# A change to a kernel

A Trainium2 kernel in raw Bass. Each change is traced through the code before it is run; then its result is given, and at the end why.

## The inputs

From the reference program:

~~~python
D_MODEL = 1024
BATCH = 1
SEQ = 256
DEPTH = 1
M_HEADS = 4
M_DQK = 128
M_DV = 128
M_CHUNK = 64
CONV_W = 4
F_HEADS = 8
F_DH = 64
Q_BLOCK = 128
N_EXPERTS = 32
TOP_K = 4
D_FF = D_MODEL
SWIGLU_ALPHA = 1.702
SWIGLU_LIMIT = 7.0
MOE_BLOCK = 256
DN_ALPHA = (2.0 * DEPTH) ** 0.25
DN_BETA = (8.0 * DEPTH) ** -0.25
LN_EPS = 1e-5
M_W = M_HEADS * M_DV
F_W = F_HEADS * F_DH
MQK_W = 2 * M_HEADS * M_DQK
MQK_OFF = 0
MV_OFF = MQK_OFF + MQK_W
MO_OFF = MV_OFF + M_W
MI_OFF = MO_OFF + M_W
MF_OFF = MI_OFF + M_HEADS
FQ_OFF = MF_OFF + M_HEADS
FK_OFF = FQ_OFF + F_W
FV_OFF = FK_OFF + F_W
FF_OFF = FV_OFF + F_W
GM_OFF = FF_OFF + F_HEADS
GF_OFF = GM_OFF + D_MODEL
IN_COLS = GF_OFF + D_MODEL
SPLIT_IDX = (MV_OFF, MO_OFF, MI_OFF, MF_OFF, FQ_OFF, FK_OFF, FV_OFF, FF_OFF, GM_OFF, GF_OFF)
kernel_name = "hybrid_mlstm_fox_moe_deepnorm"
_drawn_inputs = setup_inputs
def setup_inputs(seed: int = 0) -> dict:
    key = jax.random.key(seed)
    ks = jax.random.split(key, 20)
    L, D, E, F = DEPTH, D_MODEL, N_EXPERTS, D_FF
    def nrm(k, shape, scale):
        return jax.random.normal(k, shape, jnp.float32) * scale
    col_scale = np.ones((IN_COLS,), np.float32)
    col_scale[MV_OFF:MV_OFF + M_W] = DN_BETA
    col_scale[FV_OFF:FV_OFF + F_W] = DN_BETA
    b_off = np.zeros((IN_COLS,), np.float32)
    b_off[MF_OFF:MF_OFF + M_HEADS] = np.linspace(3.0, 6.0, M_HEADS)
    b_off[FF_OFF:FF_OFF + F_HEADS] = np.linspace(1.0, 5.0, F_HEADS)
    x = nrm(ks[0], (BATCH, SEQ, D), 1.0)
    w_in = nrm(ks[1], (L, D, IN_COLS), D ** -0.5) * jnp.asarray(col_scale)
    b_in = nrm(ks[2], (L, IN_COLS), 0.02) + jnp.asarray(b_off)
    m_conv_w = nrm(ks[3], (L, CONV_W, MQK_W), CONV_W ** -0.5)
    m_conv_b = nrm(ks[4], (L, MQK_W), 0.02)
    m_norm_g = 1.0 + nrm(ks[5], (L, M_W), 0.02)
    w_bm = nrm(ks[6], (L, M_W, D), DN_BETA * M_W ** -0.5)
    w_bf = nrm(ks[7], (L, F_W, D), DN_BETA * F_W ** -0.5)
    w_o = nrm(ks[8], (L, D, D), DN_BETA * D ** -0.5)
    ln1_g = 1.0 + nrm(ks[9], (L, D), 0.02)
    ln1_b = nrm(ks[10], (L, D), 0.02)
    w_router = nrm(ks[11], (L, D, E), D ** -0.5)
    b_router = nrm(ks[12], (L, E), 0.01)
    w_gu = nrm(ks[13], (L, E, D, 2 * F), DN_BETA * D ** -0.5)
    b_gu = nrm(ks[14], (L, E, 2 * F), 0.02)
    w_dn = nrm(ks[15], (L, E, F, D), DN_BETA * F ** -0.5)
    b_dn = nrm(ks[16], (L, E, D), 0.02)
    ln2_g = 1.0 + nrm(ks[17], (L, D), 0.02)
    ln2_b = nrm(ks[18], (L, D), 0.02)
    return {"x": x, "w_in": w_in, "b_in": b_in, "m_conv_w": m_conv_w, "m_conv_b": m_conv_b,
            "m_norm_g": m_norm_g, "w_bm": w_bm, "w_bf": w_bf, "w_o": w_o,
            "ln1_g": ln1_g, "ln1_b": ln1_b, "w_router": w_router, "b_router": b_router,
            "w_gu": w_gu, "b_gu": b_gu, "w_dn": w_dn, "b_dn": b_dn,
            "ln2_g": ln2_g, "ln2_b": ln2_b}
def setup_inputs(seed=0):
    import zlib
    import numpy as np
    out = dict(_drawn_inputs(seed))
    spreads = {}
    factors = {'m_conv_b': 8.0,
     'm_norm_g': 31.057,
     'b_router': 6.943,
     'b_gu': 8.0,
     'b_dn': 6.31,
     'ln2_g': 23.808,
     'ln2_b': 24.01,
     'w_bf': 3.361}
    for name, (base, spread) in spreads.items():
        noise = np.random.default_rng([zlib.crc32(name.encode()), seed]).standard_normal(out[name].shape)
        drawn = base * np.exp(spread * noise) if base else spread * noise
        out[name] = __import__('jax').numpy.asarray(drawn.astype(out[name].dtype))
    for name, factor in factors.items():
        out[name] = (out[name] * factor).astype(out[name].dtype)
    return out
~~~

## The kernel

This version passes the check below. Parts that the changes do not touch are left out, as marked.

~~~python
from contextlib import ExitStack
import concourse.bass as bass
from concourse import mybir
F32 = mybir.dt.float32
BF16 = mybir.dt.bfloat16
F32R = mybir.dt.float32r
I32 = mybir.dt.int32
U32 = mybir.dt.uint32
ALU = mybir.AluOpType
ACT = mybir.ActivationFunctionType
AX = mybir.AxisListType
P = 128
D = 1024
T = 256
TT = T // P
KC = D // P
M_HEADS, M_D = 4, 128
F_HEADS, F_D = 8, 64
CONV_W = 4
E = 32
TOP_K = 4
D_FF = 1024
SLOTS = 64
MAX_ITEMS = T * TOP_K // SLOTS + E - 1
ITEMS = MAX_ITEMS + 1
ALPHA = 2.0 ** 0.25
LN_EPS = 1e-5
SW_ALPHA, SW_LIMIT = 1.702, 7.0
NEG = -1e30
MQK, MV, MO, MI, MF, FQ, FK, FV, FF, GM, GF = 0, 1024, 1536, 2048, 2052, 2056, 2568, 3080, 3592, 3600, 4624
GROUPS = [MQK, MQK + 512, MV, FQ, FK, FV, MO, GM, GM + 512, GF, GF + 512]
TOKEN_MAJOR = {2, 5}
W_BM, W_BF, W_O0, W_O1 = 11, 12, 13, 14
RAW_REGIONS = 3
REGIONS = 6
RWORDS = KC * 512
ARENA = 21660
SLOT_WORDS = 2 * D_FF
RING = 2 * REGIONS
GU_SLOTS = KC
SPLITS = 4
TAIL = ["Y0", "Y1", "Y2", "O0", "Y3", "O1", "Y4", "O2", "Y5", "O3", "Y6", "Y7", "O4", "O5", "O6", "O7"]
TAIL_AT = 4 * len(GROUPS)
N_SPLIT = TAIL_AT + len(TAIL)
BLOCK_UNIT, BLOCK_BANK = [], []
# ... lines 46 to 52 left out
def tail_unit(name):
    return TAIL_AT + TAIL.index(name)
def last_unit(n):
    return 4 * n + 3 if n < 11 else tail_unit({W_BM: "Y7", W_BF: "Y7", W_O0: "O3", W_O1: "O7"}[n])
UNITS = [(1, [2 * u, 2 * u + 1]) for u in range(4)] + [(0, [0, 1, 2, 3]), (0, [4, 5, 6, 7])]
STEPS = [
# ... lines 59 to 61 left out
PARAM_ROWS = dict(mqk=0, mo=8, fq=12, fk=16, gm=20, gf=28, cw=36, cb=68, ng=76)
N_PARAM = 80
def build(nc, x, w_in, b_in, m_conv_w, m_conv_b, m_norm_g, w_bm, w_bf, w_o, ln1_g, ln1_b,
          w_router, b_router, w_gu, b_gu, w_dn, b_dn, ln2_g, ln2_b, out):
    with ExitStack() as ctx:
        def sb(name, shape, dt=F32):
            return ctx.enter_context(nc.sbuf_tensor(name, shape, dt))
        def sem(name):
            return ctx.enter_context(nc.semaphore(name))
        bank = [ctx.enter_context(nc.psum_tensor(f"bank{b}", [P, 512], F32)) for b in range(8)]
        with ExitStack() as early:
            early.enter_context(nc.sbuf_tensor("below_split", [P, RAW_REGIONS * RWORDS], F32))
            split = early.enter_context(nc.sbuf_tensor("split", [P, (REGIONS - RAW_REGIONS) * RWORDS], F32R))
            heads_split = early.enter_context(nc.sbuf_tensor("heads_split", [P, 5120], F32R))
# ... lines 76 to 78 left out
        def parts(words, n, t):
            w = n * t
            return [words[:, k * w:(k + 1) * w].rearrange("p (b t) -> p b t", t=t) for k in range(2)]
        x_hi, x_lo = parts(split[:, 0:2 * KC * T], KC, T)
        y_hi, y_lo = x_hi, x_lo
        w_split = [split[:, 2 * KC * T + 2 * KC * P * k:2 * KC * T + 2 * KC * P * (k + 1)] for k in range(SPLITS)]
        hm_hi, hm_lo = parts(heads_split[:, 0:2048], 4, T)
        hf_hi, hf_lo = parts(heads_split[:, 3072:5120], 4, T)
        def region(n):
            at_ = (n % RAW_REGIONS) * RWORDS
            return ring[:, at_:at_ + RWORDS]
        def raw_pieces(k):
            if k < TAIL_AT:
                g, q = k // 4, k % 4
                w = region(g).rearrange("p (c n) -> p c n", n=512)
                return g, [w[:, 2 * q:2 * q + 2, :] if g in TOKEN_MAJOR else w[:, :, q * P:(q + 1) * P]]
            kind, f = TAIL[k - TAIL_AT][0], int(TAIL[k - TAIL_AT][1])
            if kind == "Y":
                return W_BF, [region(n).rearrange("p (c n) -> p c n", n=D)[:, :, f * P:(f + 1) * P] for n in (W_BM, W_BF)]
            n = W_O0 + f // 4
            return n, [region(n).rearrange("p (c n) -> p c n", n=D)[:, f % 4, :]]
        def split_pieces(k, part):
            w = w_split[k % SPLITS][:, part * KC * P:(part + 1) * KC * P]
            if k < TAIL_AT and k // 4 in TOKEN_MAJOR:
                return [w.rearrange("p (c n) -> p c n", n=512)]
            if k < TAIL_AT:
                return [w.rearrange("p (c n) -> p c n", n=P)]
            if TAIL[k - TAIL_AT][0] == "Y":
                return [w[:, b * 512:(b + 1) * 512].rearrange("p (c n) -> p c n", n=P) for b in range(2)]
            return [w]
# ... lines 109 to 120 left out
        param = sb("param", [P, N_PARAM])
        gbias = sb("gbias", [P, 1])
        wr = sb("wr", [P, KC, E])
        def take(words):
            at[0] += words
            return arena[:, at[0] - words:at[0]]
# ... lines 127 to 133 left out
        gm = take(2048).rearrange("p (b t) -> p b t", t=T)
        gf = take(2048).rearrange("p (b t) -> p b t", t=T)
        mo = take(1024).rearrange("p (b t) -> p b t", t=T)
        hmT = mo
# ... lines 138 to 144 left out
        PT = pt_words.rearrange("p (u n) -> p u n", n=512)
# ... lines 146 to 166 left out
        hstat = small[:, 128:128 + 16]
        hrstd = small[:, 144:152]
        rden = small[:, 152:160]
        bn6 = small[:, 160:160 + 24]
        lstat = small[:, 184:184 + 4]
        lrstd = small[:, 188:190]
        colT = take(TT * 64).rearrange("p (a r) -> p a r", a=TT)
# ... lines 174 to 220 left out
        x_in = sem("x_in"); wg_in = sem("wg_in"); par_in = sem("par_in"); gb_in = sem("gb_in")
        bias_in = sem("bias_in"); vb_in = sem("vb_in"); wr_in = sem("wr_in"); br_in = sem("br_in")
        ln1_in = sem("ln1_in"); ln2_in = sem("ln2_in")
        blk_in = [sem(f"blk_in{n}") for n in range(15)]
        hi_sb = sem("hi_sb"); lo_sb = sem("lo_sb"); unit_used = sem("unit_used")
        slot_in = [sem(f"slot_in{k}") for k in range(RING)]
        out_done = sem("out_done")
# ... lines 228 to 238 left out
        proj_sb = sem("proj_sb"); logexp = sem("logexp"); z_sb = sem("z_sb"); rows_sb = sem("rows_sb")
        col_sb = sem("col_sb"); em_sb = sem("em_sb"); conv_sb = sem("conv_sb"); csig = sem("csig")
        max_sb = sem("max_sb"); exp_sb = sem("exp_sb"); prob_sb = sem("prob_sb"); PT_sb = sem("PT_sb")
        hf_sb = sem("hf_sb"); dec_sb = sem("dec_sb"); ptm_sb = sem("ptm_sb"); num_sb = sem("num_sb")
        hvar = sem("hvar"); hstd = sem("hstd"); hn_sb = sem("hn_sb"); gates_sig = sem("gates_sig"); hm_sb = sem("hm_sb")
        y_sb = sem("y_sb"); var1 = sem("var1"); std1 = sem("std1"); h1_sb = sem("h1_sb")
        hT_v = sem("hT_v"); hT_a = sem("hT_a"); lgmax = sem("lgmax"); gexp_sb = sem("gexp_sb")
        mask_sb = sem("mask_sb"); nb_sb = sem("nb_sb"); gpg_sb = sem("gpg_sb"); gpgT_sb = sem("gpgT_sb"); own_sb = sem("own_sb")
# ... lines 247 to 251 left out
        var2 = sem("var2"); std2 = sem("std2"); fin_sb = sem("fin_sb")
        def chunks(w):
            return w.rearrange("(c p) n -> p c n", p=P)
        def rows(v):
            return v.rearrange("(r p) -> r p", p=P)
        win = w_in[0]
# ... lines 258 to 260 left out
        def _(sp):
            for tt in range(TT):
                sp.dma_start(h[:, tt, :], x[0, tt * P:(tt + 1) * P, :]).then_inc(x_in, 16)
            def load_block(n):
                if n < 11:
                    sp.dma_start(region(n).rearrange("p (c n) -> p c n", n=512),
                                 chunks(win[:, GROUPS[n]:GROUPS[n] + 512])).then_inc(blk_in[n], 16)
                else:
                    src = {W_BM: w_bm[0], W_BF: w_bf[0], W_O0: w_o[0][0:512, :], W_O1: w_o[0][512:D, :]}[n]
                    sp.dma_start(region(n).rearrange("p (c n) -> p c n", n=D), chunks(src)).then_inc(blk_in[n], 16)
            load_block(0)
            sp.wait_ge(wg_zero, 1)
            for dst, src, n in ((0, MF, 4), (32, FF, 8), (64, MI, 4)):
                sp.dma_start(wg[:, :, dst:dst + n], chunks(win[:, src:src + n])).then_inc(wg_in, 16)
                sp.dma_start(gbias[dst:dst + n, :], bin_[src:src + n].rearrange("(p a) -> p a", a=1)).then_inc(gb_in, 16)
            for name, src in (("mqk", bin_[MQK:MQK + 1024]), ("mo", bin_[MO:MO + 512]), ("fq", bin_[FQ:FQ + 1024]),
                              ("gm", bin_[GM:GM + 2048]), ("cw", m_conv_w[0].rearrange("j n -> (j n)")),
                              ("cb", m_conv_b[0]), ("ng", m_norm_g[0])):
                r = PARAM_ROWS[name]
                src = rows(src)
                sp.dma_start(param_raw[r:r + src.shape[0], :], src).then_inc(par_in, 16)
            load_block(1)
            load_block(2)
# ... lines 284 to 286 left out
            for tt in range(TT):
                sp.dma_start(vm[:, tt, :, 0:M_D], bin_[MV:MV + 512].rearrange("(a h d) -> a h d", a=1, h=M_HEADS)
                             .to_broadcast([P, M_HEADS, M_D])).then_inc(vb_in, 16)
                sp.dma_start(fv[:, tt, :], bin_[FV:FV + 512].rearrange("(a n) -> a n", a=1)
                             .to_broadcast([P, 512])).then_inc(vb_in, 16)
            sp.dma_start(wr[:, :, :], chunks(w_router[0])).then_inc(wr_in, 16)
            def load_when_split(n):
                sp.wait_ge(lo_sb, last_unit(n - RAW_REGIONS) + 1)
                load_block(n)
            for n in range(3, W_O1):
                load_when_split(n)
            sp.wait_ge(N_ps, M_HEADS)
            sp.wait_ge(V_ps, 4)
            sp.dma_start(br, b_router[0:1, :].to_broadcast([P, E])).then_inc(br_in, 16)
            load_when_split(W_O1)
            def load_slot(k, e):
                if k < GU_SLOTS:
                    src = w_gu[0, e, k * P:(k + 1) * P, :] if isinstance(e, int) else \
                        w_gu[0][bass.ds(e, 1), k * P:(k + 1) * P, :].rearrange("a p n -> p (a n)")
                    sp.dma_start(slot[k], src).then_inc(slot_in[k], 16)
                else:
                    f0 = (k - GU_SLOTS) * 2 * P
                    src = chunks(w_dn[0, e, f0:f0 + 2 * P, :]) if isinstance(e, int) else \
                        w_dn[0][bass.ds(e, 1), f0:f0 + 2 * P, :].rearrange("a (c p) n -> p (a c) n", p=P)
                    sp.dma_start(slot[k].rearrange("p (c n) -> p c n", n=D), src).then_inc(slot_in[k], 16)
            for n in (W_BF, W_O0):
                sp.wait_ge(lo_sb, last_unit(n) + 1)
# ... lines 314 to 340 left out
            def link(ins):
                count[0] += 1
                ins.then_inc(pool_chain, 1)
                pool.wait_ge(pool_chain, count[0])
# ... lines 345 to 400 left out
        def _(pe):
            def transposes(src, banks, done, idn=ident):
                for g in range(4):
                    for c in range(2):
                        for tt in range(TT):
                            last = pe.transpose(bank[banks[g]][:, (c * TT + tt) * P:(c * TT + tt + 1) * P],
                                                src[:, tt, (2 * g + c) * P:(2 * g + c + 1) * P], idn[:, :])
                    last.then_inc(done, 1)
# ... lines 409 to 413 left out
            def product(out, stationary, moving, start, stop):
                (s_hi, s_lo), (m_hi, m_lo) = stationary, moving
                pe.matmul(out, s_hi, m_hi, start=start, stop=False)
                pe.matmul(out, s_hi, m_lo, start=False, stop=False)
                return pe.matmul(out, s_lo, m_hi, start=False, stop=stop)
            state = {"unit": 0}
            def project(g, q):
# ... lines 421 to 432 left out
                else:
                    n = BLOCK_UNIT.index(k)
                    before = [m for m in range(n) if BLOCK_BANK[m] == BLOCK_BANK[n]]
                    if before and before[-1] < 8:
                        pe.wait_ge(u_sb, before[-1] + 1)
                    elif before:
                        pe.wait_ge(proj_sb, before[-1] - 7)
                    for c in range(KC):
                        last = product(bank[BLOCK_BANK[n]][:, 0:T], [p[:, c, :] for p in w],
# ... lines 442 to 451 left out
            for k in range(2, 24):
                project(k // 4, k % 4)
                if k == 8:
                    pe.wait_ge(rows_sb, 1)
                    pe.wait_ge(par_sb, 1)
                    for tt in range(TT):
                        last = pe.transpose(bank[3][:, tt * P:(tt + 1) * P], rowpack[:, tt * P:(tt + 1) * P], ident[:, :])
                    last.then_inc(col_ps, 1)
            def scores(u):
                tt, heads = UNITS[u]
                if u == 0:
                    pe.wait_ge(proj_sb, 12)
                    pe.wait_ge(rows_sb, 1)
                    pe.wait_ge(consts, 2)
                    pe.wait_ge(col_sb, 1)
                if u >= 2:
                    pe.wait_ge(exp_sb, u - 1)
                n = (tt + 1) * P
                for j, hd in enumerate(heads):
                    o = bank[2 + u % 2][:, j * n:(j + 1) * n]
                    pe.matmul(o, fqT[:, hd // 2, tt * P:(tt + 1) * P], fkz[:, hd, 0:n], start=True, stop=False)
                    pe.matmul(o, sel[:, hd, :], rowF[:, 0:n], start=False, stop=False)
                    last = pe.matmul(o[:, n - P:n], identb[:, :], maskS[:, :], start=False, stop=True)
                last.then_inc(S_ps, 1)
            def turn(u):
                pe.wait_ge(prob_sb, u + 1)
                if u >= 2:
                    pe.wait_ge(PT_sb, u - 1)
                for j in range(4):
                    last = pe.transpose(bank[4 + u % 2][:, j * P:(j + 1) * P], pr[:, u % 2, j * P:(j + 1) * P], ident[:, :])
                last.then_inc(T_ps, 1)
# ... lines 483 to 509 left out
            def numerators(hd):
                pe.wait_ge(ptm_sb, hd + 1)
                if hd == 0:
                    pe.wait_ge(PT_sb, 6)
                if hd >= 2:
                    pe.wait_ge(num_sb, hd - 1)
                o = bank[4 + hd % 2]
                w = ptm[:, hd % 2, :]
                pe.matmul(o[:, 0:M_D + 1], w[:, 0:P], vm[:, 0, hd, :], start=True, stop=True)
                pe.matmul(o[:, T:T + M_D + 1], w[:, P:T], vm[:, 0, hd, :], start=True, stop=False)
                pe.matmul(o[:, T:T + M_D + 1], w[:, T:T + P], vm[:, 1, hd, :], start=False, stop=True).then_inc(N_ps, 1)
            kinds = {"S": scores, "T": turn, "V": values, "B": decay, "N": numerators}
            for k, steps in enumerate(STEPS):
                for s in steps:
                    kinds[s[0]](int(s[1]))
                if k == 18:
                    pe.wait_ge(hn_sb, 1)
                    for b in range(2):
                        for j in range(2):
                            for tt in range(TT):
                                last = pe.transpose(bank[2 + b][:, (j * TT + tt) * P:(j * TT + tt + 1) * P],
                                                    hml[:, tt, 2 * b + j, :], ident[:, :])
                        last.then_inc(hm_ps, 1)
                project(6 + k // 4, k % 4)
            def branches(f):
                k = tail_unit(f"Y{f}")
                if f == 0:
                    pe.wait_ge(hm_lo_sb, 2)
                    pe.wait_ge(hf_lo_sb, 1)
                    pe.wait_ge(num_sb, 4)
# ... lines 540 to 548 left out
            def mix(c, tt, j):
                w = [split_pieces(tail_unit(f"O{c}"), part)[0][:, j * 512:(j + 1) * 512] for part in range(2)]
                return product(bank[2 * tt + j][:, :], [y[:, c, tt * P:(tt + 1) * P] for y in (y_hi, y_lo)], w,
                               c == 0, c == KC - 1)
            def mix_both(c):
                if c == 0:
                    pe.wait_ge(proj_sb, 32)
                    pe.wait_ge(hm_sb, 2)
                pe.wait_ge(lo_sb, tail_unit(f"O{c}") + 1)
                pe.wait_ge(y_sb, c + 1)
                for tt in range(TT):
                    for j in range(2):
                        last = mix(c, tt, j)
                last.then_inc(unit_used, 1)
# ... lines 563 to 586 left out
            def open_sums(tt):
                for j in range(2):
                    pe.matmul(bank[4 + 2 * tt + j][:, :], aident[:, :], h[:, tt, j * 512:(j + 1) * 512],
                              start=True, stop=False, skip_group_check=True)
# ... lines 591 to 615 left out
            def gather():
                for c in range(KC):
                    for tt in range(TT):
                        last = pe.matmul(bank[3][:, c * SLOTS:(c + 1) * SLOTS], h[:, tt, c * P:(c + 1) * P],
                                         pick[:, tt, :], start=(tt == 0), stop=(tt == TT - 1))
                last.then_inc(xg_ps, 1)
            def scatter():
                for tt in range(TT):
                    for j in range(2):
                        last = pe.matmul(bank[4 + 2 * tt + j][:, :], gatedT[64 * j:64 * j + 64, tt, :],
                                         ydn[64 * j:64 * j + 64, :], start=False, stop=False, skip_group_check=True)
                last.then_inc(scat_ps, 1)
# ... lines 628 to 679 left out
        def _(sc):
            count = [0]
            def link(ins):
                count[0] += 1
                ins.then_inc(a_chain, 1)
                sc.wait_ge(a_chain, count[0])
            def split_high(k):
                n, pieces = raw_pieces(k)
                if k in (0, TAIL_AT) or raw_pieces(k - 1)[0] != n:
                    sc.wait_ge(blk_in[n], 16)
                    if n == W_BF:
                        sc.wait_ge(blk_in[W_BM], 16)
                if k >= SPLITS:
                    sc.wait_ge(unit_used, k - SPLITS + 1)
                for src, dst in zip(pieces, split_pieces(k, 0)):
                    last = sc.copy(dst, src)
                last.then_inc(hi_sb, 1)
            for g in range(4):
                sc.wait_ge(xT_ps, g + 1)
                sc.copy(x_hi[:, 2 * g:2 * g + 2, :], bank[4 + g][:, :].rearrange("p (c t) -> p c t", t=T)).then_inc(x_hi_sb, 1)
            for k in range(2):
                split_high(k)
            for g in range(4):
                sc.wait_ge(x_lo_sb, g + 1)
                sc.copy(hT[:, 2 * g:2 * g + 2, :], bank[4 + g][:, :].rearrange("p (c t) -> p c t", t=T)).then_inc(xT_a, 1)
            for k in range(2, SPLITS):
                split_high(k)
            def conv_sigmoid(b):
                sc.wait_ge(conv_sb, b + 1)
                if b >= 2:
                    sc.wait_ge(qk_sb, b - 1)
                sc.activation(sg_c[:, b % 2, :], cv[:, b % 2, :], ACT.Sigmoid).then_inc(csig, 1)
# ... lines 712 to 733 left out
            def softmax_exp(u):
                tt, heads = UNITS[u]
                n = (tt + 1) * P
                sc.wait_ge(max_sb, u + 1)
                if u >= 2:
                    sc.wait_ge(T_ps, u - 1)
                for j in range(len(heads)):
                    last = sc.activation(pr[:, u % 2, j * n:(j + 1) * n], bank[2 + u % 2][:, j * n:(j + 1) * n], ACT.Exp,
                                         bias=negmax[:, 4 * u + j:4 * u + j + 1],
                                         accum_out=rsum[:, 4 * u + j:4 * u + j + 1])
                last.then_inc(exp_sb, 1)
            def decay_exp(hd):
                sc.wait_ge(B_ps, hd + 1)
                if hd >= 2:
                    sc.wait_ge(ptm_sb, hd - 1)
                for s, (o, n) in enumerate(((0, T), (T, P))):
                    sc.activation(dec[:, hd % 2, o:o + n], bank[2][:, o:o + n], ACT.Exp,
                                  bias=colT[:, s, hd:hd + 1]).then_inc(dec_sb, 1)
            def open_gate(g, blocks):
                sc.wait_ge(proj_sb, blocks)
                sc.activation(g, g, ACT.Sigmoid).then_inc(gates_sig, 1)
            for k, steps in enumerate(STEPS):
                for s in steps:
                    if s[0] == "S":
                        softmax_exp(int(s[1]))
                    if s[0] == "B":
                        decay_exp(int(s[1]))
                split_high(24 + k + SPLITS)
                if k == 12:
                    open_gate(mo, 16)
                if k == 13:
                    open_gate(gm[:, 0:4, :], 24)
                if k == 14:
                    sc.wait_ge(hf_sb, 4)
                    sc.copy(hf_hi, hfT).then_inc(hf_hi_sb, 1)
                if k == 15:
                    sc.wait_ge(hvar, 1)
                    sc.activation(hrstd, hrstd, ACT.Sqrt).then_inc(hstd, 1)
                if k == 16:
                    open_gate(gm[:, 4:8, :], 24)
                if k == 17:
                    open_gate(gf[:, 0:4, :], 28)
            for b in range(2):
                sc.wait_ge(hm_sb, b + 1)
                sc.copy(hm_hi[:, 2 * b:2 * b + 2, :], hmT[:, 2 * b:2 * b + 2, :]).then_inc(hm_hi_sb, 1)
            open_gate(gf[:, 4:8, :], 32)
            for k in range(TAIL_AT + SPLITS, N_SPLIT):
                split_high(k)
            for tt in range(TT):
                sc.wait_ge(var1, tt + 1)
                sc.activation(lrstd[:, tt:tt + 1], lrstd[:, tt:tt + 1], ACT.Sqrt).then_inc(std1, 1)
            for tt in range(TT):
                sc.wait_ge(hT_ps, 2 * tt + 2)
                sc.copy(hT[:, 4:8, tt * P:(tt + 1) * P], bank[5 + 2 * tt][:, :].rearrange("p (c t) -> p c t", t=P)).then_inc(hT_a, 1)
            for tt in range(TT):
                sc.wait_ge(lgmax, tt + 1)
# ... lines 790 to 792 left out
            def take_tokens():
                sc.copy(xgT, bank[3][:, :].rearrange("p (c s) -> p c s", s=SLOTS)).then_inc(xg_sb, 1)
            sc.wait_ge(xg_ps, 1)
            take_tokens()
            with sc.Fori(0, n) as i:
# ... lines 798 to 801 left out
                sc.wait_ge(tr_ps, i + 1)
                sc.copy(gatedT, bank[1][:, 0:T].rearrange("p (a t) -> p a t", a=TT)).then_inc(gatedT_sb, 1)
                sc.wait_ge(released, i * RING + RING)
                sc.copy(ydn, bank[2][:, :]).then_inc(ydn_sb, 1)
# ... lines 806 to 808 left out
        def _(v):
            count = [0]
            def link(ins):
                count[0] += 1
                ins.then_inc(v_chain, 1)
                v.wait_ge(v_chain, count[0])
            def split_low(k):
                v.wait_ge(hi_sb, k + 1)
                for src, hi, lo in zip(raw_pieces(k)[1], split_pieces(k, 0), split_pieces(k, 1)):
                    last = v.tensor_tensor(lo, src, hi.bitcast(F32), ALU.subtract)
                last.then_inc(lo_sb, 1)
# ... lines 820 to 828 left out
            def gate_inputs():
                v.wait_ge(gate_ps, 1)
                v.wait_ge(gb_in, 48)
                link(v.tensor_scalar(z, bank[2][0:64, 0:T], gbias[0:64, :], None, ALU.add))
                v.scalar_tensor_tensor(out=ln1p, in0=z, scalar=-1.0, in1=z, op0=ALU.mult, op1=ALU.min).then_inc(z_sb, 1)
                v.tensor_scalar(gate_in[0:4, :], bank[2][64:68, 0:T], gbias[64:68, :], None, ALU.add)
            def gate_rows():
                v.wait_ge(logexp, 1)
                link(v.scalar_tensor_tensor(out=logf, in0=z, scalar=0.0, in1=ln1p, op0=ALU.min, op1=ALU.subtract))
                v.wait_ge(consts, 2)
                link(v.tensor_tensor_scan(z, ones256, logf, 0.0, ALU.mult, ALU.add))
                link(v.tensor_tensor(rowpack[0:4, :], gate_in[0:4, :], z[0:4, :], ALU.subtract))
                link(v.tensor_tensor_scan(ln1p[0:4, :], rowpack[0:4, :], rowpack[0:4, :], 0.0, ALU.max, ALU.max))
                v.tensor_scalar(rowM[0:4, :], ln1p[0:4, :], -1.0, None, ALU.mult)
                v.scalar_tensor_tensor(out=rowpack[32:36, :], in0=z[0:4, :], scalar=-1.0, in1=ln1p[0:4, :],
                                       op0=ALU.mult, op1=ALU.subtract)
                v.tensor_scalar(rowF[0:8, :], z[32:40, :], -1.0, None, ALU.mult).then_inc(rows_sb, 1)
# ... lines 846 to 859 left out
            def silu(b):
                v.wait_ge(csig, b + 1)
                v.scalar_tensor_tensor(out=qk[:, b, :], in0=cv[:, b % 2, :], scalar=1.0 if b < 4 else M_D ** -0.5,
                                       in1=sg_c[:, b % 2, :], op0=ALU.mult, op1=ALU.mult).then_inc(qk_sb, 1)
# ... lines 864 to 872 left out
            silu(7)
            for k in range(8, 24):
                v.wait_ge(unit_used, k + 1)
                split_low(k + SPLITS)
                if k == 9:
                    v.wait_ge(col_ps, 1)
                    v.tensor_copy(colT, bank[3][:, 0:TT * P].rearrange("p (a r) -> p a r", a=TT)[:, :, 0:64]).then_inc(col_sb, 1)
                b = k % 4
                if k == 11:
                    v.wait_ge(vb_in, 64)
                    for tt in range(TT):
                        v.tensor_tensor(vm[:, tt, :, 0:M_D], bank[6 + tt][:, :].rearrange("p (h d) -> p h d", h=M_HEADS),
                                        vm[:, tt, :, 0:M_D], ALU.add).then_inc(proj_sb, 1)
                elif 12 <= k < 16:
                    v.tensor_scalar(fqT[:, b, :], bank[b % 2][:, 0:T], param[:, 12 + b:13 + b], F_D ** -0.5,
                                    ALU.add, ALU.mult).then_inc(proj_sb, 1)
                elif 16 <= k < 20:
                    for j in range(2):
                        r = slice(64 * j, 64 * j + 64)
                        last = v.tensor_scalar(fkz[r, 2 * b + j, :], bank[b % 2][r, 0:T], param[r, 16 + b:17 + b], None, ALU.add)
                    last.then_inc(proj_sb, 1)
                elif k == 23:
                    for tt in range(TT):
                        v.tensor_tensor(fv[:, tt, :], bank[6 + tt][:, :], fv[:, tt, :], ALU.add).then_inc(proj_sb, 1)
            def row_max(u):
                tt, heads = UNITS[u]
                k = len(heads)
                v.wait_ge(S_ps, u + 1)
                link(v.tensor_reduce(negmax[:, 4 * u:4 * u + k],
                                     bank[2 + u % 2][:, :].rearrange("p (k n) -> p k n", k=k), AX.X, ALU.max))
                v.tensor_scalar(negmax[:, 4 * u:4 * u + k], negmax[:, 4 * u:4 * u + k], -1.0, None, ALU.mult).then_inc(max_sb, 1)
            def normalise(u):
                tt, heads = UNITS[u]
                k = len(heads)
                v.wait_ge(exp_sb, u + 1)
                r = rrec[:, 4 * u:4 * u + k]
                link(v.reciprocal(r, rsum[:, 4 * u:4 * u + k]))
                pp = pr[:, u % 2, :].rearrange("p (k n) -> p k n", k=k)
                v.tensor_tensor(pp, pp, r.unsqueeze(2).to_broadcast([P, k, 512 // k]), ALU.mult).then_inc(prob_sb, 1)
            def take_turned(u):
                v.wait_ge(T_ps, u + 1)
                if u == 0:
                    v.wait_ge(bias3_done, 1)
                v.tensor_copy(PT[:, u, :], bank[4 + u % 2][:, :]).then_inc(PT_sb, 1)
            def take_values(pair):
                v.wait_ge(V_ps, pair + 1)
                v.tensor_copy(hfT[:, pair, :], bank[6 + pair % 2][:, 0:T]).then_inc(hf_sb, 1)
            def weigh(hd):
                v.wait_ge(dec_sb, 2 * hd + 2)
                if hd >= 2:
                    v.wait_ge(N_ps, hd - 1)
                v.tensor_tensor(ptm[:, hd % 2, :], bank[3][:, 0:384], dec[:, hd % 2, :], ALU.mult).then_inc(ptm_sb, 1)
            def divide(hd):
# ... lines 926 to 940 left out
                for tt in range(TT):
                    link(v.bn_stats(bn6[:, 6 * tt:6 * tt + 6], hml[:, tt, hd, :]))
                    k = 2 * (tt * M_HEADS + hd)
                    v.bn_aggr(hstat[:, k:k + 2], bn6[:, 6 * tt:6 * tt + 6])
            after = {0: [], 1: ["n0"], 2: ["n1"], 3: ["n2"], 4: ["n3"], 5: ["n4"], 6: ["n5"], 7: ["w0"], 8: ["w1"],
                     10: ["w2"], 12: ["w3"]}
            kinds = {"S": row_max, "T": take_turned, "V": take_values, "N": divide, "n": normalise, "w": weigh}
            dest = [mo[:, b, :] for b in range(4)] + [gm[:, b, :] for b in range(8)] + [gf[:, b, :] for b in range(8)]
            pcol = [8 + b for b in range(4)] + [20 + b for b in range(8)] + [28 + b for b in range(8)]
            for k, steps in enumerate(STEPS):
                for s in after.get(k, []) + [s for s in steps if s[0] != "B"]:
                    kinds[s[0]](int(s[1]))
                v.wait_ge(unit_used, 24 + k + 1)
                v.tensor_scalar(dest[k], bank[k % 2][:, 0:T], param[:, pcol[k]:pcol[k] + 1], None, ALU.add).then_inc(proj_sb, 1)
                split_low(24 + k + SPLITS)
                if k == 13:
                    v.wait_ge(proj_sb, 26)
                    v.tensor_scalar(hrstd, hstat.rearrange("p (k s) -> p k s", s=2)[:, :, 1], LN_EPS, None, ALU.add).then_inc(hvar, 1)
                if k == 15:
                    v.wait_ge(hstd, 1)
                    link(v.reciprocal(hrstd, hrstd))
                    for tt in range(TT):
                        for hd in range(M_HEADS):
                            j = tt * M_HEADS + hd
                            last = v.tensor_scalar(hml[:, tt, hd, :], hml[:, tt, hd, :], hstat[:, 2 * j:2 * j + 1],
                                                   hrstd[:, j:j + 1], ALU.subtract, ALU.mult)
                    last.then_inc(hn_sb, 1)
                if k == 16:
                    v.wait_ge(hf_hi_sb, 1)
                    v.tensor_tensor(hf_lo, hfT, hf_hi.bitcast(F32), ALU.subtract).then_inc(hf_lo_sb, 1)
                if k == 18:
                    v.wait_ge(gates_sig, 1)
                    for b in range(2):
                        v.wait_ge(hm_ps, b + 1)
                        for hd in (2 * b, 2 * b + 1):
                            ng = PARAM_ROWS["ng"] + hd
                            last = v.scalar_tensor_tensor(out=hmT[:, hd, :], in0=bank[2 + b][:, (hd % 2) * T:(hd % 2 + 1) * T],
                                                          scalar=param[:, ng:ng + 1], in1=mo[:, hd, :],
                                                          op0=ALU.mult, op1=ALU.mult)
                        last.then_inc(hm_sb, 1)
            def merge(f):
                v.wait_ge(unit_used, tail_unit(f"Y{f}") + 1)
                v.wait_ge(gates_sig, 5 if f >= 4 else 4)
                v.tensor_tensor(gm[:, f, :], bank[4 + f % 2][:, 0:T], gm[:, f, :], ALU.mult)
                link(v.tensor_tensor(gf[:, f, :], bank[6 + f % 2][:, 0:T], gf[:, f, :], ALU.mult))
                link(v.tensor_tensor(gm[:, f, :], gm[:, f, :], gf[:, f, :], ALU.add))
                link(v.tensor_copy(y_hi[:, f, :], gm[:, f, :]))
                v.tensor_tensor(y_lo[:, f, :], gm[:, f, :], y_hi[:, f, :].bitcast(F32), ALU.subtract).then_inc(y_sb, 1)
            for b in range(2):
                v.wait_ge(hm_hi_sb, b + 1)
                v.tensor_tensor(hm_lo[:, 2 * b:2 * b + 2, :], hmT[:, 2 * b:2 * b + 2, :],
                                hm_hi[:, 2 * b:2 * b + 2, :].bitcast(F32), ALU.subtract).then_inc(hm_lo_sb, 1)
            for t, name in enumerate(TAIL):
                if name[0] == "Y":
                    merge(int(name[1]))
                if t + SPLITS < len(TAIL):
                    split_low(TAIL_AT + t + SPLITS)
            def statistics(src, tt):
                for j in range(2):
                    last = v.bn_stats(bn6[:, 12 * tt + 6 * j:12 * tt + 6 * j + 6], src(j))
                link(last)
                link(v.bn_aggr(lstat[:, 2 * tt:2 * tt + 2], bn6[:, 12 * tt:12 * tt + 12]))
            var = lstat.rearrange("p (k s) -> p k s", s=2)[:, :, 1]
            for tt in range(TT):
# ... lines 1005 to 1010 left out
                link(v.bn_aggr(lstat[:, 2 * tt:2 * tt + 2], bn6[:, 12 * tt:12 * tt + 12]))
                v.tensor_scalar(lrstd[:, tt:tt + 1], lstat[:, 2 * tt + 1:2 * tt + 2], LN_EPS, None, ALU.add).then_inc(var1, 1)
                if tt == 0:
                    v.wait_ge(ln1_in, 32)
# ... lines 1015 to 1072 left out
            def pick_tokens(i):
                for tt in range(TT):
                    last = v.tensor_scalar(pick[:, tt, :], iota_slot, local[:, tt, bass.ds(i, 1)], None, ALU.is_equal)
                last.then_inc(pick_sb, 1)
            def gate_tokens(i):
                for tt in range(TT):
                    for j in range(2):
                        last = v.tensor_scalar(gated[:, tt, 64 * j:64 * j + 64], iota_slot, local[:, tt, bass.ds(i, 1)],
                                               igate[:, tt, bass.ds(i, 1)], ALU.is_equal, ALU.mult)
                last.then_inc(gated_sb, 1)
            def select_bias(i):
                v.tensor_scalar(selb, ones_b[0:96, 0:SLOTS], own[0:96, bass.ds(i, 1)], None, ALU.mult).then_inc(selb_sb, 1)
# ... lines 1085 to 1124 left out
NAMES = ["x", "w_in", "b_in", "m_conv_w", "m_conv_b", "m_norm_g", "w_bm", "w_bf", "w_o", "ln1_g", "ln1_b",
         "w_router", "b_router", "w_gu", "b_gu", "w_dn", "b_dn", "ln2_g", "ln2_b"]
def kernel(**inputs):
# ... lines 1128 to 1132 left out
    for name in NAMES:
        a = np.ascontiguousarray(inputs[name])
        arrays[f"in_{name}"] = a
        args[name] = nc.dram_tensor(f"in_{name}", a.shape, mybir.dt.from_np(a.dtype), kind="ExternalInput").ap()
    out = nc.dram_tensor("out_h", (1, T, D), F32, kind="ExternalOutput").ap()
# ... lines 1138 to 1141 left out
~~~

## The check

Each version is built for the chip and then run in the instruction-level simulator with its race detector on. The run must end, and the outputs must be finite and agree with the reference within bounds. A version can fail by a data race, a semaphore race, a deadlock, NaN or inf, wrong values, a read of memory that it has not written, or a refusal by the build. The simulator fills memory that was never written with NaN and refuses most reads of bytes that still belong to an earlier tile.

## Change 1, to the kernel above

~~~diff
--- before.py
+++ after.py
@@ -30,7 +30,7 @@
 MQK, MV, MO, MI, MF, FQ, FK, FV, FF, GM, GF = 0, 1024, 1536, 2048, 2052, 2056, 2568, 3080, 3592, 3600, 4624
 GROUPS = [MQK, MQK + 512, MV, FQ, FK, FV, MO, GM, GM + 512, GF, GF + 512]
 TOKEN_MAJOR = {2, 5}
-W_BM, W_BF, W_O0, W_O1 = 11, 12, 13, 14
+W_BM, W_BF, W_O0, W_O1, WO_MID = 11, 12, 13, 14, 15
 RAW_REGIONS = 3
 REGIONS = 6
 RWORDS = KC * 512
@@ -82,6 +82,7 @@
         x_hi, x_lo = parts(split[:, 0:2 * KC * T], KC, T)
         y_hi, y_lo = x_hi, x_lo
         w_split = [split[:, 2 * KC * T + 2 * KC * P * k:2 * KC * T + 2 * KC * P * (k + 1)] for k in range(SPLITS)]
+        wo_mid = sb("wo_mid", [P, 2 * D])
         hm_hi, hm_lo = parts(heads_split[:, 0:2048], 4, T)
         hf_hi, hf_lo = parts(heads_split[:, 3072:5120], 4, T)
         def region(n):
@@ -95,6 +96,8 @@
             kind, f = TAIL[k - TAIL_AT][0], int(TAIL[k - TAIL_AT][1])
             if kind == "Y":
                 return W_BF, [region(n).rearrange("p (c n) -> p c n", n=D)[:, :, f * P:(f + 1) * P] for n in (W_BM, W_BF)]
+            if f // 2 == 2:
+                return WO_MID, [wo_mid[:, (f % 2) * D:(f % 2 + 1) * D]]
             n = W_O0 + f // 4
             return n, [region(n).rearrange("p (c n) -> p c n", n=D)[:, f % 4, :]]
         def split_pieces(k, part):
@@ -221,7 +224,8 @@
         x_in = sem("x_in"); wg_in = sem("wg_in"); par_in = sem("par_in"); gb_in = sem("gb_in")
         bias_in = sem("bias_in"); vb_in = sem("vb_in"); wr_in = sem("wr_in"); br_in = sem("br_in")
         ln1_in = sem("ln1_in"); ln2_in = sem("ln2_in")
-        blk_in = [sem(f"blk_in{n}") for n in range(15)]
+        blk_in = [sem(f"blk_in{n}") for n in range(16)]
+        half_in = [sem(f"half_in{b}") for b in range(2)]
         hi_sb = sem("hi_sb"); lo_sb = sem("lo_sb"); unit_used = sem("unit_used")
         slot_in = [sem(f"slot_in{k}") for k in range(RING)]
         out_done = sem("out_done")
@@ -240,7 +244,7 @@
         col_sb = sem("col_sb"); em_sb = sem("em_sb"); conv_sb = sem("conv_sb"); csig = sem("csig")
         max_sb = sem("max_sb"); exp_sb = sem("exp_sb"); prob_sb = sem("prob_sb"); PT_sb = sem("PT_sb")
         hf_sb = sem("hf_sb"); dec_sb = sem("dec_sb"); ptm_sb = sem("ptm_sb"); num_sb = sem("num_sb")
-        hvar = sem("hvar"); hstd = sem("hstd"); hn_sb = sem("hn_sb"); gates_sig = sem("gates_sig"); hm_sb = sem("hm_sb")
+        hvar = sem("hvar"); heads_stat = sem("heads_stat"); hstd = sem("hstd"); hn_sb = sem("hn_sb"); gates_sig = sem("gates_sig"); hm_sb = sem("hm_sb")
         y_sb = sem("y_sb"); var1 = sem("var1"); std1 = sem("std1"); h1_sb = sem("h1_sb")
         hT_v = sem("hT_v"); hT_a = sem("hT_a"); lgmax = sem("lgmax"); gexp_sb = sem("gexp_sb")
         mask_sb = sem("mask_sb"); nb_sb = sem("nb_sb"); gpg_sb = sem("gpg_sb"); gpgT_sb = sem("gpgT_sb"); own_sb = sem("own_sb")
@@ -262,11 +266,21 @@
             for tt in range(TT):
                 sp.dma_start(h[:, tt, :], x[0, tt * P:(tt + 1) * P, :]).then_inc(x_in, 16)
             def load_block(n):
-                if n < 11:
+                if n == WO_MID:
+                    sp.dma_start(wo_mid[:, :].rearrange("p (c n) -> p c n", n=D), chunks(w_o[0][512:768, :])).then_inc(blk_in[n], 16)
+                elif n == W_O1:
+                    sp.dma_start(region(n).rearrange("p (c n) -> p c n", n=D)[:, 2:4, :],
+                                 chunks(w_o[0][768:D, :])).then_inc(blk_in[n], 16)
+                elif n == 0:
+                    for b in range(2):
+                        o = GROUPS[0] + 256 * b
+                        sp.dma_start(region(n).rearrange("p (c n) -> p c n", n=512)[:, :, 256 * b:256 * b + 256],
+                                     chunks(win[:, o:o + 256])).then_inc(half_in[b], 16)
+                elif n < 11:
                     sp.dma_start(region(n).rearrange("p (c n) -> p c n", n=512),
                                  chunks(win[:, GROUPS[n]:GROUPS[n] + 512])).then_inc(blk_in[n], 16)
                 else:
-                    src = {W_BM: w_bm[0], W_BF: w_bf[0], W_O0: w_o[0][0:512, :], W_O1: w_o[0][512:D, :]}[n]
+                    src = {W_BM: w_bm[0], W_BF: w_bf[0], W_O0: w_o[0][0:512, :]}[n]
                     sp.dma_start(region(n).rearrange("p (c n) -> p c n", n=D), chunks(src)).then_inc(blk_in[n], 16)
             load_block(0)
             sp.wait_ge(wg_zero, 1)
@@ -293,6 +307,7 @@
             def load_when_split(n):
                 sp.wait_ge(lo_sb, last_unit(n - RAW_REGIONS) + 1)
                 load_block(n)
+            load_block(WO_MID)
             for n in range(3, W_O1):
                 load_when_split(n)
             sp.wait_ge(N_ps, M_HEADS)
@@ -460,7 +475,7 @@
             def scores(u):
                 tt, heads = UNITS[u]
                 if u == 0:
-                    pe.wait_ge(proj_sb, 12)
+                    pe.wait_ge(proj_sb, 10)
                     pe.wait_ge(rows_sb, 1)
                     pe.wait_ge(consts, 2)
                     pe.wait_ge(col_sb, 1)
@@ -522,7 +537,7 @@
             for k, steps in enumerate(STEPS):
                 for s in steps:
                     kinds[s[0]](int(s[1]))
-                if k == 18:
+                if k == 17:
                     pe.wait_ge(hn_sb, 1)
                     for b in range(2):
                         for j in range(2):
@@ -685,7 +700,9 @@
                 sc.wait_ge(a_chain, count[0])
             def split_high(k):
                 n, pieces = raw_pieces(k)
-                if k in (0, TAIL_AT) or raw_pieces(k - 1)[0] != n:
+                if n == 0:
+                    sc.wait_ge(half_in[k // 2], 16)
+                elif k == TAIL_AT or raw_pieces(k - 1)[0] != n:
                     sc.wait_ge(blk_in[n], 16)
                     if n == W_BF:
                         sc.wait_ge(blk_in[W_BM], 16)
@@ -758,24 +775,25 @@
                         softmax_exp(int(s[1]))
                     if s[0] == "B":
                         decay_exp(int(s[1]))
+                if k == 14:
+                    sc.wait_ge(hvar, 1)
+                    sc.activation(hrstd, hrstd, ACT.Sqrt).then_inc(hstd, 1)
+                if k == 18:
+                    for b in range(2):
+                        sc.wait_ge(hm_sb, b + 1)
+                        sc.copy(hm_hi[:, 2 * b:2 * b + 2, :], hmT[:, 2 * b:2 * b + 2, :]).then_inc(hm_hi_sb, 1)
                 split_high(24 + k + SPLITS)
                 if k == 12:
                     open_gate(mo, 16)
                 if k == 13:
-                    open_gate(gm[:, 0:4, :], 24)
-                if k == 14:
                     sc.wait_ge(hf_sb, 4)
                     sc.copy(hf_hi, hfT).then_inc(hf_hi_sb, 1)
+                if k == 14:
+                    open_gate(gm[:, 0:4, :], 24)
                 if k == 15:
-                    sc.wait_ge(hvar, 1)
-                    sc.activation(hrstd, hrstd, ACT.Sqrt).then_inc(hstd, 1)
-                if k == 16:
                     open_gate(gm[:, 4:8, :], 24)
                 if k == 17:
                     open_gate(gf[:, 0:4, :], 28)
-            for b in range(2):
-                sc.wait_ge(hm_sb, b + 1)
-                sc.copy(hm_hi[:, 2 * b:2 * b + 2, :], hmT[:, 2 * b:2 * b + 2, :]).then_inc(hm_hi_sb, 1)
             open_gate(gf[:, 4:8, :], 32)
             for k in range(TAIL_AT + SPLITS, N_SPLIT):
                 split_high(k)
@@ -873,10 +891,6 @@
             silu(7)
             for k in range(8, 24):
                 v.wait_ge(unit_used, k + 1)
-                split_low(k + SPLITS)
-                if k == 9:
-                    v.wait_ge(col_ps, 1)
-                    v.tensor_copy(colT, bank[3][:, 0:TT * P].rearrange("p (a r) -> p a r", a=TT)[:, :, 0:64]).then_inc(col_sb, 1)
                 b = k % 4
                 if k == 11:
                     v.wait_ge(vb_in, 64)
@@ -894,6 +908,10 @@
                 elif k == 23:
                     for tt in range(TT):
                         v.tensor_tensor(fv[:, tt, :], bank[6 + tt][:, :], fv[:, tt, :], ALU.add).then_inc(proj_sb, 1)
+                split_low(k + SPLITS)
+                if k == 9:
+                    v.wait_ge(col_ps, 1)
+                    v.tensor_copy(colT, bank[3][:, 0:TT * P].rearrange("p (a r) -> p a r", a=TT)[:, :, 0:64]).then_inc(col_sb, 1)
             def row_max(u):
                 tt, heads = UNITS[u]
                 k = len(heads)
@@ -941,21 +959,38 @@
                 for tt in range(TT):
                     link(v.bn_stats(bn6[:, 6 * tt:6 * tt + 6], hml[:, tt, hd, :]))
                     k = 2 * (tt * M_HEADS + hd)
-                    v.bn_aggr(hstat[:, k:k + 2], bn6[:, 6 * tt:6 * tt + 6])
-            after = {0: [], 1: ["n0"], 2: ["n1"], 3: ["n2"], 4: ["n3"], 5: ["n4"], 6: ["n5"], 7: ["w0"], 8: ["w1"],
-                     10: ["w2"], 12: ["w3"]}
+                    last = v.bn_aggr(hstat[:, k:k + 2], bn6[:, 6 * tt:6 * tt + 6])
+                last.then_inc(heads_stat, 1)
+            before = {1: "n0", 2: "n1", 3: "n2", 4: "n3", 5: "n4", 6: "n5"}
+            after = {6: "w0", 7: "w1", 9: "w2", 11: "w3"}
             kinds = {"S": row_max, "T": take_turned, "V": take_values, "N": divide, "n": normalise, "w": weigh}
             dest = [mo[:, b, :] for b in range(4)] + [gm[:, b, :] for b in range(8)] + [gf[:, b, :] for b in range(8)]
             pcol = [8 + b for b in range(4)] + [20 + b for b in range(8)] + [28 + b for b in range(8)]
             for k, steps in enumerate(STEPS):
-                for s in after.get(k, []) + [s for s in steps if s[0] != "B"]:
-                    kinds[s[0]](int(s[1]))
+                for s in [before.get(k)] + [s for s in steps if s[0] != "B"] + [after.get(k)]:
+                    if s:
+                        kinds[s[0]](int(s[1]))
+                if k == 13:
+                    v.wait_ge(heads_stat, M_HEADS)
+                    v.tensor_scalar(hrstd, hstat.rearrange("p (k s) -> p k s", s=2)[:, :, 1], LN_EPS, None, ALU.add).then_inc(hvar, 1)
+                if k == 17:
+                    v.wait_ge(gates_sig, 1)
+                    for b in range(2):
+                        v.wait_ge(hm_ps, b + 1)
+                        for hd in (2 * b, 2 * b + 1):
+                            ng = PARAM_ROWS["ng"] + hd
+                            last = v.scalar_tensor_tensor(out=hmT[:, hd, :], in0=bank[2 + b][:, (hd % 2) * T:(hd % 2 + 1) * T],
+                                                          scalar=param[:, ng:ng + 1], in1=mo[:, hd, :],
+                                                          op0=ALU.mult, op1=ALU.mult)
+                        last.then_inc(hm_sb, 1)
+                if k == 18:
+                    for b in range(2):
+                        v.wait_ge(hm_hi_sb, b + 1)
+                        v.tensor_tensor(hm_lo[:, 2 * b:2 * b + 2, :], hmT[:, 2 * b:2 * b + 2, :],
+                                        hm_hi[:, 2 * b:2 * b + 2, :].bitcast(F32), ALU.subtract).then_inc(hm_lo_sb, 1)
                 v.wait_ge(unit_used, 24 + k + 1)
                 v.tensor_scalar(dest[k], bank[k % 2][:, 0:T], param[:, pcol[k]:pcol[k] + 1], None, ALU.add).then_inc(proj_sb, 1)
                 split_low(24 + k + SPLITS)
-                if k == 13:
-                    v.wait_ge(proj_sb, 26)
-                    v.tensor_scalar(hrstd, hstat.rearrange("p (k s) -> p k s", s=2)[:, :, 1], LN_EPS, None, ALU.add).then_inc(hvar, 1)
                 if k == 15:
                     v.wait_ge(hstd, 1)
                     link(v.reciprocal(hrstd, hrstd))
@@ -968,16 +1003,6 @@
                 if k == 16:
                     v.wait_ge(hf_hi_sb, 1)
                     v.tensor_tensor(hf_lo, hfT, hf_hi.bitcast(F32), ALU.subtract).then_inc(hf_lo_sb, 1)
-                if k == 18:
-                    v.wait_ge(gates_sig, 1)
-                    for b in range(2):
-                        v.wait_ge(hm_ps, b + 1)
-                        for hd in (2 * b, 2 * b + 1):
-                            ng = PARAM_ROWS["ng"] + hd
-                            last = v.scalar_tensor_tensor(out=hmT[:, hd, :], in0=bank[2 + b][:, (hd % 2) * T:(hd % 2 + 1) * T],
-                                                          scalar=param[:, ng:ng + 1], in1=mo[:, hd, :],
-                                                          op0=ALU.mult, op1=ALU.mult)
-                        last.then_inc(hm_sb, 1)
             def merge(f):
                 v.wait_ge(unit_used, tail_unit(f"Y{f}") + 1)
                 v.wait_ge(gates_sig, 5 if f >= 4 else 4)
@@ -986,10 +1011,6 @@
                 link(v.tensor_tensor(gm[:, f, :], gm[:, f, :], gf[:, f, :], ALU.add))
                 link(v.tensor_copy(y_hi[:, f, :], gm[:, f, :]))
                 v.tensor_tensor(y_lo[:, f, :], gm[:, f, :], y_hi[:, f, :].bitcast(F32), ALU.subtract).then_inc(y_sb, 1)
-            for b in range(2):
-                v.wait_ge(hm_hi_sb, b + 1)
-                v.tensor_tensor(hm_lo[:, 2 * b:2 * b + 2, :], hmT[:, 2 * b:2 * b + 2, :],
-                                hm_hi[:, 2 * b:2 * b + 2, :].bitcast(F32), ALU.subtract).then_inc(hm_lo_sb, 1)
             for t, name in enumerate(TAIL):
                 if name[0] == "Y":
                     merge(int(name[1]))
~~~

### Trace

1. The diff in order.
 - Constants: WO_MID = 15.
 - New `wo_mid`, [128, 2048] fp32, 8192 bytes per partition.
 - `raw_pieces`: O4 and O5 come from `wo_mid`.
 - Semaphores: `blk_in[15]`, `half_in[0..1]`, `heads_stat`.
 - `load_block`: block 0 in two halves, W_O1 loads chunks 2:4 only, WO_MID loads rows 512:768. One early `load_block(WO_MID)`.
 - PE: `scores` waits `proj_sb` 10, not 12; hml transposes into banks 2 and 3 move from step 18 to 17.
 - ScalarE: `half_in` waits; Sqrt to k=14; `hm_hi` copies to k=18; `hf_hi` to k=13; gm gates to k=14 and 15.
 - VectorE: `split_low` and the colT copy after the block's add; `heads_stat`; `weigh` at the end of the preceding step; `hvar` earlier at k=13; hmT at k=17; `hm_lo` at k=18.

2. Do the halves of block 0 match their readers? Units 0 to 3 have n = 0, and `sc.wait_ge(half_in[k // 2], 16)` gives half 0 for units 0 and 1 (columns 0:256) and half 1 for units 2 and 3 (256:512). Each semaphore carries one DMA, so 16 means landed, as the Trainium skill's DMA page requires. Unit 4 sees n change from 0 to 1 and waits `blk_in[1]`. Nothing printed waits `blk_in[0]`, which is no longer incremented. VectorE reads raw words only after `hi_sb`, behind that wait.

3. Are O4 to O7 addressed correctly? f=4 and 5 satisfy `f // 2 == 2` and read `wo_mid` words 0:1024 and 1024:2048, loaded from rows 512:640 and 640:768. f=6 and 7 give n=14, `f % 4` = 2 and 3; the load fills `[:, 2:4, :]` from rows 768:1024. In TAIL, O4 follows Y7, so n changes from 12 to 15 and ScalarE waits `blk_in[15]`. O5 shares that wait. O6 changes to 14 and waits `blk_in[14]`. The source is [128, 1024], like the target piece `[w]`.

4. Can the loads overwrite live words? `load_block(WO_MID)` is the only write to `wo_mid`. W_O1 goes to region 14 % 3 = 2, which held W_BM; `load_when_split(W_O1)` still waits `lo_sb` 56, after Y7. Slot loads over raw regions keep their `lo_sb` waits.

5. Does `wo_mid` fit, and does it overlap anything? ring is presumably 98304 bytes and arena 86640. Whether h and hT are separate is in omitted lines, so the total cannot be formed. It also cannot be seen whether arena is allocated before `wo_mid`. The `def parts` line is already dedented out of `early`, and three lines are omitted before it, room for ring and arena. Were arena later, `wo_mid` would take the bytes of `heads_split[:, 0:2048]`, i.e. hm_hi and hm_lo. This stays a residual doubt on unseen lines.

6. Is `proj_sb` 10 enough for scores? Increments are two at k=11 (vm), four for fqT (6), four for fkz (10), two at k=23 (12). Of these, scores read fqT and fkz only, so 10 covers them. Bank 2's and bank 3's older readers are closed by `rows_sb` and `col_sb`. The fv words and banks 6 and 7 matter to `values`, which is omitted; it needs PT, and `PT_sb` comes from `take_turned`, issued after both fv adds on VectorE, whose queue is strict FIFO by the skill's PSUM page.

7. Does moving `split_low` behind the adds stall anything? At k=11 VectorE first waits `vb_in` 64; those DMAs are issued before `load_when_split(3)`, so they do not need a later `lo_sb`. ScalarE's `split_high(k+4)` needs `unit_used` k+1 and, at the first unit of a block, `blk_in[n]`, whose load waits for `lo_sb` k-4. PE's next units are already split up to k+3. At k=9 the colT copy still follows `col_ps`, which PE posts after unit 8. No cycle.

8. Do the earlier `weigh` calls lock? w0 moves from the start of step 7 to the end of step 6, ahead of unit 30's evacuation. Suppose its decay sat as late as PE's step 7. PE would have to pass unit 30, whose `lo_sb` 31 came at VectorE's k=2 and whose bank was freed by the evacuation at k=4. So PE does not need unit 30's evacuation in VectorE's step 6. w2 at step 9 needs `N_ps` 1, and unit 33 on PE likewise needs only the evacuation at k=7. Both the order among these calls and banks 2 and 3 are unchanged.

9. Can `heads_stat` 4 be met? `divide` adds one per head, on the tt=1 `bn_aggr`. The former code computed `hrstd` from all of hstat at k=13, so the four divides were in steps 0 to 13; the new wait stands after those steps. It replaces `v.wait_ge(proj_sb, 26)` and directly guards the read of hstat.

10. ScalarE then waits `hvar` at k=14 before `split_high(42)`. VectorE needs only `hi_sb` 41 to reach that point, given at ScalarE k=12. VectorE k=15 waits `hstd`, given at k=14. This chain is acyclic. The `hf_hi` copy at k=13 waits `hf_sb` 4, and follows `split_high(41)`, whose `unit_used` 38 puts PE past its step 13 work, numerators included. Words it reuses in arena are thus past their PE readers.

11. hml at step 17: PE waits `hn_sb`, posted by VectorE at k=15 after `split_low(43)`. That needs `hi_sb` 44, given at ScalarE k=15 on `unit_used` 40. VectorE k=17 waits `hm_ps`, posted by PE before project unit 41, so VectorE does not wait for its own evacuation. `gates_sig` 1 came at k=12. Banks 2 and 3 are next written by `mix`, behind `hm_sb` 2.

12. ScalarE k=18 waits `hm_sb` 1 and 2 (VectorE k=17), VectorE k=18 waits `hm_hi_sb` (ScalarE k=18, before `split_high(46)`). Each points to earlier work. Could the earlier `hm_hi` write hit hml words still being transposed, if they alias? ScalarE passed `split_high(45)` at k=17, which waited `unit_used` 42; unit 41 follows both transposes on PE, and matmuls complete in program order. hfT's last read is VectorE k=16, ahead of `hm_sb`. Everything live until the tail was already kept apart from hm.

13. Gate counts: mo 1 (k=12), gm 2 and 3 (k=14, 15), gf 4 (k=17), 5 at the end. Both gm calls wait `proj_sb` 24, reached at VectorE k=11; `merge` still asks for 4 or 5. The order of the counts is unchanged.

14. Weighing: no printed line yields a race, a cycle or a wrong address. The riskiest access is the early `hm_hi` write at k=18, closed by `sc.wait_ge(unit_used, k - SPLITS + 1)` at unit 45 together with `hm_sb`. The remaining doubt is the placement and space of `wo_mid`, where a build refusal would be met first. The forecast is that the version passes.

Verdict before the run: it passes the check (chance of passing: 79 in 100).

### Result

The version passed the check.

## Why change 1 passed

A near version failed with a semaphore race:

~~~text
SemaphoreRace: Activation (I-2138) waits for semaphore $110 blk_in0 >= 16, which can be met by SP (I-54) (incremented it to 16) and also by SP (I-55) (incremented it to 32): on hardware the wait may pass after either.
~~~

From that version to this one:

~~~diff
--- before.py
+++ after.py
@@ -226,4 +226,5 @@
         ln1_in = sem("ln1_in"); ln2_in = sem("ln2_in")
         blk_in = [sem(f"blk_in{n}") for n in range(16)]
+        half_in = [sem(f"half_in{b}") for b in range(2)]
         hi_sb = sem("hi_sb"); lo_sb = sem("lo_sb"); unit_used = sem("unit_used")
         slot_in = [sem(f"slot_in{k}") for k in range(RING)]
@@ -275,5 +276,5 @@
                         o = GROUPS[0] + 256 * b
                         sp.dma_start(region(n).rearrange("p (c n) -> p c n", n=512)[:, :, 256 * b:256 * b + 256],
-                                     chunks(win[:, o:o + 256])).then_inc(blk_in[n], 16)
+                                     chunks(win[:, o:o + 256])).then_inc(half_in[b], 16)
                 elif n < 11:
                     sp.dma_start(region(n).rearrange("p (c n) -> p c n", n=512),
@@ -701,5 +702,5 @@
                 n, pieces = raw_pieces(k)
                 if n == 0:
-                    sc.wait_ge(blk_in[n], 16 * (k // 2 + 1))
+                    sc.wait_ge(half_in[k // 2], 16)
                 elif k == TAIL_AT or raw_pieces(k - 1)[0] != n:
                     sc.wait_ge(blk_in[n], 16)
~~~

Block 0 now arrives as two DMAs, and this is where the near version broke. Each half has its own semaphore: `.then_inc(half_in[b], 16)` on the load, `sc.wait_ge(half_in[k // 2], 16)` in `split_high`. Units 0 and 1 wait on half 0 (columns 0:256), units 2 and 3 on half 1. Each semaphore receives one increment of 16, so only one DMA can meet each wait.

The near version put both halves on `blk_in[n]` and waited `16 * (k // 2 + 1)`. The message names that fault: Activation (I-2138) waits `blk_in0 >= 16`, which SP (I-54) or SP (I-55) can meet. The two loads are issued with no wait between them, so 16 does not say which half landed.

The rule comes from the message, and the Trainium skill's DMA page agrees: with two DMAs in flight on one semaphore, a wait can pass before the earlier one has fully landed, because the later one's engines fill the count; it asks for one semaphore per in-flight slot. On a chip the near version could thus split stale words of the first half (not run). In the near version, a wait of 32 before units 0 and 1 as well would have been safe, since only both DMAs together reach it.

The trace in hindsight. The forecast was right. Step 2 decided it: "Each semaphore carries one DMA, so 16 means landed" is the exact property the near version lacked, although the step did not name the shared-semaphore hazard. Step 5 rested on left-out lines: the placement of `wo_mid` and the space total; the pass settles for this check that the build accepts it and the results agree. Step 6 leaned on the omitted `values`, step 8 on the omitted `decay`, and steps 8 to 10 on the left-out entries of STEPS; the simulator's race detector reported nothing there, which settles nothing about the chip.

To carry over. When one load is split into several DMAs in flight together, check that each wait for a part uses a semaphore only that part increments, or waits for the total of all parts.
